# A change to a kernel

A Trainium2 kernel in Tile for eight cores. Each change is traced through the code before it is run; then its result is given, and at the end why.

## The inputs

From the reference program:

~~~python
D_MODEL = 1024
BATCH = 1
SEQ = 4096
DEPTH = 1
MIX_WIDTH = D_MODEL
A_WIDTH = MIX_WIDTH // 2
A_HEADS = 4
A_HEAD_DIM = A_WIDTH // A_HEADS
CHUNK = 128
CONV_K = 5
B_WIDTH = MIX_WIDTH - A_WIDTH
B_HEAD_DIM = 64
B_Q_HEADS = B_WIDTH // B_HEAD_DIM
B_KV_HEADS = 2
Q_PER_KV = B_Q_HEADS // B_KV_HEADS
WINDOW = 128
BLOCK = 128
N_BUCKETS = 32
MAX_DISTANCE = 128
EPS = 1e-6
NEG_INF = -1e30
IN_COLS = (2 * A_WIDTH + A_WIDTH + A_WIDTH + A_WIDTH + 4 * A_HEADS
           + B_WIDTH + 2 * B_KV_HEADS * B_HEAD_DIM + B_WIDTH)
kernel_name = 'hybrid_mlstm_swa_parallel_heads'
_drawn_inputs = setup_float32
def setup_float32(seed: int = 0) -> dict:
    key = jax.random.key(0)
    ks = jax.random.split(key, 12)
    f32 = jnp.float32
    x = jax.random.normal(ks[0], (BATCH, SEQ, D_MODEL), f32)
    norm_w = 1.0 + 0.02 * jax.random.normal(ks[1], (DEPTH, D_MODEL), f32)
    w_in = jax.random.normal(ks[2], (DEPTH, D_MODEL, IN_COLS), f32) * (D_MODEL ** -0.5)
    conv_w = jax.random.normal(ks[3], (DEPTH, CONV_K, 2 * A_WIDTH), f32) * (CONV_K ** -0.5)
    conv_b = 0.02 * jax.random.normal(ks[4], (DEPTH, 2 * A_WIDTH), f32)
    ig_b = 0.1 * jax.random.normal(ks[5], (DEPTH, 2 * A_HEADS), f32)
    fg_b = (jnp.tile(jnp.linspace(3.0, 6.0, A_HEADS, dtype=f32), 2)[None, :]
            + 0.1 * jax.random.normal(ks[6], (DEPTH, 2 * A_HEADS), f32))
    gate_b = jnp.concatenate([ig_b, fg_b], axis=-1)
    mhn_w = 1.0 + 0.02 * jax.random.normal(ks[7], (DEPTH, A_WIDTH), f32)
    sink = 0.5 * jax.random.normal(ks[8], (DEPTH, B_Q_HEADS), f32)
    rel_bias = 0.5 * jax.random.normal(ks[9], (N_BUCKETS, B_Q_HEADS), f32)
    w_out = jax.random.normal(ks[10], (DEPTH, MIX_WIDTH, D_MODEL), f32) * (MIX_WIDTH ** -0.5)
    final_norm_w = 1.0 + 0.02 * jax.random.normal(ks[11], (D_MODEL,), f32)
    return {'x': x, 'norm_w': norm_w, 'w_in': w_in, 'conv_w': conv_w, 'conv_b': conv_b,
            'gate_b': gate_b, 'mhn_w': mhn_w, 'sink': sink, 'rel_bias': rel_bias,
            'w_out': w_out, 'final_norm_w': final_norm_w}
def setup_float32(seed=0):
    import zlib
    import numpy as np
    out = dict(_drawn_inputs(seed))
    spreads = {}
    factors = {'norm_w': 3.337,
     'conv_b': 46.183,
     'mhn_w': 23.536,
     'sink': 64.0,
     'rel_bias': 3.081,
     'final_norm_w': 8.004}
    for name, (base, spread) in spreads.items():
        noise = np.random.default_rng([zlib.crc32(name.encode()), seed]).standard_normal(out[name].shape)
        drawn = base * np.exp(spread * noise) if base else spread * noise
        out[name] = jnp.asarray(drawn.astype(out[name].dtype))
    for name, factor in factors.items():
        out[name] = (out[name] * factor).astype(out[name].dtype)
    return out
def setup_inputs():
    return {k: jnp.asarray(v).astype(jnp.bfloat16) for k, v in setup_float32(0).items()}
~~~

## The kernel

This version passes the check below.

~~~python
import math
import ml_dtypes
import numpy as np
import concourse.bass as bass
import concourse.tile as tile
from concourse import mybir
from concourse.kernels.custom_comms.mesh import (
    tile_mesh_allgather_device,
    tile_mesh_alltoall_device,
)
F32 = mybir.dt.float32
BF = mybir.dt.bfloat16
AF = mybir.ActivationFunctionType
ALU = mybir.AluOpType
AX = mybir.AxisListType
GROUPS = [list(range(8))]
NEG = -1e30
EPS = 1e-6
LN2 = math.log(2.0)
LN_SCALE = -0.5 * math.log(128.0)
DBG = None
def input_shard_spec():
    return {}
def _bucket(rel):
    n = abs(rel)
    ret = 16 if rel > 0 else 0
    if n < 8:
        return ret + n
    starts = [8, 12, 16, 23, 32, 46, 64, 91]
    return ret + 7 + sum(1 for s in starts if n >= s)
def _consts():
    bf = np.zeros((128, 128 + 512 + 512 + 512 + 128), np.float32)
    bf[0, 1664:1792] = 1.0
    bf[64, 1664:1792] = 1.0
    bf[:, 0:128] = np.eye(128)
    s = np.arange(128)[:, None]
    t = np.arange(128)[None, :]
    bf[:, 128:640] = np.tile(np.where(s <= t, 0.0, NEG), (1, 4))
    bf[:, 640:1152] = np.tile(np.where(s >= t, 0.0, NEG), (1, 4))
    for d in range(512):
        rel = d - 255
        if d < 511 and abs(rel) <= 128:
            bf[_bucket(rel), 1152 + d] = 1.0
        else:
            bf[32, 1152 + d] = NEG
    f = np.zeros((128, 160), np.float32)
    f[:, 0:128] = np.eye(128)
    for p in range(128):
        half, q, r = p // 64, (p % 64) // 32, p % 32
        if r < 12:
            rep, h = r // 4, r % 4
            f[p, 128 + q * 4 + h] = 1.0
            if half == 0 and rep == 0:
                f[p, 136 + q * 4 + h] = 1.0
            f[p, 144] = -1.0 if rep >= 1 else 0.0
            f[p, 145] = -1.0 if rep >= 2 else 0.0
            f[p, 146 + (half * 8 + q * 4 + h) % 14] = 0.0
    g = np.zeros((128, 16), np.float32)
    for p in range(128):
        half, q, r = p // 64, (p % 64) // 32, p % 32
        if r < 12:
            g[p, half * 8 + q * 4 + r % 4] = 1.0
    f = np.concatenate([f[:, :146], g], axis=1)
    core = np.zeros((8, 128, 16), np.float32)
    for c in range(8):
        core[c, :, 0] = 1.0 if c > 0 else 0.0
        core[c, :, 1] = 1.0 if c < 7 else 0.0
        core[c, :, 2] = 0.0 if c > 0 else NEG
        core[c, :, 3] = 0.0 if c < 7 else NEG
        core[c, 0:32, 4 + c] = 1.0
        core[c, 32:64, 4 + 7 - c] = 1.0
        core[c, (c // 4) * 32 + c % 4, 12] = 1.0
        core[c, :, 13] = 1.0 if c < 4 else 0.0
        core[c, :, 14] = 0.0 if c < 4 else 1.0
    return bf.astype(ml_dtypes.bfloat16), f, core
def kernel(tc, ins, outs):
    nc = tc.nc
    cbf_np, cf_np, core_np = _consts()
    cbf_d = nc.inline_tensor(cbf_np, name="cbf")
    cf_d = nc.inline_tensor(cf_np, name="cf")
    core_d = nc.inline_tensor(core_np, name="corec")
    x = ins["x"][0]
    w_in = ins["w_in"][0]
    w_out = ins["w_out"][0]
    out = outs[0][0]
    import contextlib
    ET = mybir.EngineType
    es = contextlib.ExitStack()
    with es:
        cp = es.enter_context(tc.tile_pool(name="const", bufs=1, side="left"))
        pp = es.enter_context(tc.psum_pool(name="ps", bufs=1))
        dp = es.enter_context(tc.tile_pool(name="dr", bufs=1, space=bass.MemoryType.DRAM))
        e2s = contextlib.ExitStack()
        e2 = e2s.enter_context(tc.tile_pool(name="e2", bufs=1, side="left"))
        early = contextlib.ExitStack()
        ep = early.enter_context(tc.tile_pool(name="early", bufs=1, side="right"))
        es.enter_context(tc.manual_schedule(engines={ET.PE, ET.Activation, ET.DVE, ET.Pool}))
        NB = {"M": 4, "A": 2, "T": 1, "V": 1}
        def bank(shape, dt=F32, tag="M"):
            return pp.tile(shape, dt, tag=tag, name="bank" + tag, bufs=NB[tag])
        def dbg(name, ap):
            if DBG is None:
                return
            d = nc.dram_tensor(name, list(ap.shape), ap.dtype)
            nc.sync.dma_start(out=d[...], in_=ap)
            DBG[name] = 1
        clock = [0.0]
        def mm(out, lhsT, rhs, **kw):
            n = 1
            for d in rhs.shape[1:]:
                n *= d
            clock[0] += max(n, 56) / 1950.0
            return nc.tensor.matmul(out, lhsT, rhs, **kw)
        def tr(out, in_, idn):
            clock[0] += 0.066
            return nc.tensor.transpose(out, in_, idn)
        act = nc.scalar.activation
        vec = nc.vector
        flags = set()
        def need(flag):
            while flag not in flags:
                yield None
        def until(t):
            while clock[0] < t:
                yield None
        def run(streams, optional=()):
            st = [[0.0, n, g, r, True] for n, (g, r) in enumerate(streams)]
            st += [[0.0, 99 + n, g, r, False] for n, (g, r) in enumerate(optional)]
            now = 0.0
            while any(e[4] for e in st):
                progressed = False
                for e in sorted(st, key=lambda e: (e[0], e[1])):
                    try:
                        c = next(e[2])
                    except StopIteration:
                        st.remove(e)
                        progressed = True
                        break
                    if c is not None:
                        now = max(now, e[0])
                        e[0] += c / e[3]
                        progressed = True
                        break
                    e[0] = max(e[0], now + 1e-6)
                if not progressed:
                    clock[0] += 0.5
        pid = nc.sync.partition_id()
        xs = cp.tile([128, 6, 1024], BF, name="xs")
        for i in range(4):
            nc.sync.dma_start(out=xs[:, 1 + i, :], in_=x[bass.ds(pid * 512 + i * 128, 128), :])
        cbf = cp.tile([128, 1792], BF, name="cbf_s")
        cf = cp.tile([128, 162], F32, name="cf_s")
        pc = cp.tile([128, 16], F32, name="pc_s")
        prow = ep.tile([128, 128], BF, name="prow")
        nc.vector.memset(prow[:], 0.0)
        gb = cp.tile([128, 16], BF, name="gb")
        sinkb = cp.tile([128, 8], BF, name="sinkb")
        rb = cp.tile([64, 8], BF, name="rb")
        vec.memset(rb[:], 0.0)
        vec.memset(rb[32:33, :], 1.0)
        mhnb = cp.tile([128, 512], BF, name="mhnb")
        fnwb = cp.tile([128, 1024], BF, name="fnwb")
        nc.scalar.dma_start(out=cbf[:, 0:128], in_=cbf_d[:, 0:128])
        warm = cp.tile([128, 1], F32, name="warm")
        vec.memset(warm[:], 1.0)
        act(out=warm[:], in_=warm[:], func=AF.Exp)
        nc.gpsimd.dma_start(out=prow[0:40, :], in_=ins["conv_w"][0].rearrange("j (c p) -> (j c) p", p=128))
        nc.gpsimd.dma_start(out=prow[40:48, :], in_=ins["conv_b"][0].rearrange("(c p) -> c p", p=128))
        nc.gpsimd.dma_start(out=prow[48:56, :], in_=ins["norm_w"][0].rearrange("(c p) -> c p", p=128))
        nc.gpsimd.dma_start(out=rb[0:32, :], in_=ins["rel_bias"][:, :])
        def wload(c0, name="w", pool=e2, n=512, bufs=4):
            t = pool.tile([128, 8, n], BF, name=name, bufs=bufs)
            nc.sync.dma_start(out=t[:], in_=w_in[:, c0:c0 + n].rearrange("(k p) c -> p k c", p=128))
            return t
        wv = wload(1024)
        nc.sync.dma_start(out=cbf[:, 1152:1792], in_=cbf_d[:, 1152:1792])
        nc.sync.dma_start(out=cf[:], in_=cf_d[:, :])
        nc.sync.dma_start(out=pc[:], in_=core_d[bass.ds(pid, 1), :, :].rearrange("a p k -> (a p) k"))
        wg = wload(2560, "wg", ep, 16, 1)
        nc.sync.dma_start(out=xs[:, 0, :], in_=x[bass.ds((pid * 512 + 3968) % 4096, 128), :])
        nc.sync.dma_start(out=xs[:, 5, :], in_=x[bass.ds((pid * 512 + 512) % 4096, 128), :])
        nc.sync.dma_start(out=gb[:], in_=ins["gate_b"][0:1, :].to_broadcast([128, 16]))
        nc.sync.dma_start(out=sinkb[:], in_=ins["sink"][0:1, :].to_broadcast([128, 8]))
        wkvb = wload(3088, "wkvb", e2, 256, 1)
        wqb = wload(2576)
        ident = cbf[:, 0:128]
        identf = cf[:, 0:128]
        lnsc = cp.tile([128, 3], F32, name="lnsc")
        vec.memset(lnsc[:, 0:1], LN_SCALE - LN2)
        vec.memset(lnsc[:, 1:2], LN_SCALE - 2 * LN2)
        vec.memset(lnsc[:, 2:3], -LN2)
        onesf = cp.tile([64, 128], F32, name="onesf")
        vec.memset(onesf[:], 1.0)
        mhalf = cp.tile([128, 4], F32, name="mhalf")
        vec.memset(mhalf[:], -0.5)
        WG = ep.tile([128, 8, 128], BF, name="WG")
        vec.memset(WG[:], 0.0)
        LT = cp.tile([128, 512], BF, name="LT")
        vec.memset(LT[64:128, :], 1.0)
        LTc = cp.tile([128, 4, 128], BF, name="LTc")
        vec.memset(LTc[64:128, :, :], 1.0)
        RB = cp.tile([128, 512], BF, name="RB")
        vec.memset(RB[0:64, :], 1.0)
        vaug = cp.tile([128, 4, 4, 130], BF, name="vaug")
        vec.memset(vaug[:, :, :, 128:130], 1.0)
        z1 = ep.tile([64, 2], F32, name="z1")
        vec.memset(z1[:, 0:1], 0.0)
        vec.memset(z1[:, 1:2], 1.0)
        mo = cp.tile([64, 9], F32, name="mo")
        vec.memset(mo[:], 0.0)
        pprow = bank([128, 64], BF)
        tr(pprow[:], prow[0:64, :], cbf[0:64, 0:64])
        pcol = cp.tile([128, 64], F32, name="pcol")
        vec.tensor_copy(pcol[:], pprow[:])
        def rsqrt(dst, src, scale, eps):
            nc.gpsimd.tensor_scalar(out=dst, in0=src, scalar1=scale, scalar2=eps, op0=ALU.mult, op1=ALU.add)
            nc.gpsimd.tensor_tensor(out=dst, in0=dst, in1=mhalf[:, 0:dst.shape[1]], op=ALU.pow)
        ss = cp.tile([128, 6], F32, name="ss")
        rs = cp.tile([128, 6], F32, name="rs")
        hT = e2.tile([128, 8, 768], BF, name="hT")
        HM = 128
        hns = {}
        def norm_a(i):
            hn = ep.tile([128, 1024], BF, name="hn", bufs=4)
            hns[i] = hn
            act(out=hn[:], in_=xs[:, i, :], func=AF.Square, accum_out=ss[:, i:i + 1])
            rsqrt(rs[:, i:i + 1], ss[:, i:i + 1], 1.0 / 1024, EPS)
            if i == 0:
                vec.tensor_tensor(out=rs[:, 0:1], in0=rs[:, 0:1], in1=pc[:, 0:1], op=ALU.mult)
            if i == 5:
                vec.tensor_tensor(out=rs[:, 5:6], in0=rs[:, 5:6], in1=pc[:, 1:2], op=ALU.mult)
            vec.tensor_scalar(out=hn[:], in0=xs[:, i, :], scalar1=rs[:, i:i + 1], scalar2=None, op0=ALU.mult)
        def norm_b(i):
            pt = bank([128, 8, 128], BF, "A")
            for k in range(8):
                tr(pt[:, k, :], hns[i][:, k * 128:(k + 1) * 128], ident)
            vec.tensor_tensor(
                out=hT[:, :, i * 128:(i + 1) * 128], in0=pt[:],
                in1=pcol[:, 48:56].unsqueeze(2).to_broadcast([128, 8, 128]), op=ALU.mult)
        def vproj(c):
            pv = bank([128, 512])
            for k in range(8):
                mm(pv[:], hT[:, k, HM + c * 128:HM + (c + 1) * 128], wv[:, k, :], start=(k == 0), stop=(k == 7))
            act(out=vaug[:, c, :, 0:128], in_=pv[:].rearrange("p (h d) -> p h d", h=4), func=AF.Copy)
        diag = ep.tile([128, 40, 128], BF, name="diag")
        def diags(a, b):
            for i in range(a, b):
                ii = (i % 5) * 8 + (4, 5, 6, 7, 0, 1, 2, 3)[i // 5]
                nc.gpsimd.tensor_scalar(out=diag[:, ii, :], in0=ident, scalar1=pcol[:, ii:ii + 1], scalar2=0.0, op0=ALU.mult, op1=ALU.add)
        norm_a(1)
        norm_a(2)
        norm_b(1)
        norm_a(3)
        norm_b(2)
        norm_a(4)
        norm_b(3)
        diags(0, 20)
        vproj(0)
        prb = bank([8, 512])
        mm(prb[:], rb[:, 0:8], cbf[0:64, 1152:1664], start=True, stop=True)
        rbt = ep.tile([8, 512], BF, name="rbt")
        vec.tensor_copy(rbt[:], prb[:])
        tscr = dp.tile([8, 128, 512], BF, name="tscr")
        nc.sync.dma_start(out=tscr[:, :, :], in_=rbt[:].unsqueeze(1).to_broadcast([8, 128, 512]))
        wk = wload(512)
        Bm = cp.tile([128, 8, 384], BF, name="Bm")
        ta = tscr[:, :, :]
        nc.sync.dma_start(out=Bm[:], in_=bass.AP(ta.tensor, ta.offset + 127, [[511, 128], [65536, 8], [1, 384]]))
        wq = wload(0)
        nc.sync.dma_start(out=cbf[:, 128:1152], in_=cbf_d[:, 128:1152])
        nc.sync.dma_start(out=mhnb[:], in_=ins["mhn_w"][0:1, :].to_broadcast([128, 512]))
        nc.sync.dma_start(out=fnwb[:], in_=ins["final_norm_w"][:].unsqueeze(0).to_broadcast([128, 1024]))
        for half in range(2):
            for q in range(2):
                p0 = half * 64 + q * 32
                g0 = half * 8 + q * 4
                for r in range(3):
                    vec.tensor_copy(WG[:, :, p0 + r * 4:p0 + r * 4 + 4], wg[:, :, g0:g0 + 4])
        norm_b(4)
        norm_a(0)
        norm_a(5)
        diags(20, 40)
        gsel = cp.tile([128, 16], F32, name="gsel")
        vec.tensor_tensor(out=gsel[:], in0=gb[:], in1=cf[:, 146:162], op=ALU.mult)
        gbias = cp.tile([128, 1], F32, name="gbias")
        vec.tensor_reduce(out=gbias[:], in_=gsel[:], axis=AX.X, op=ALU.add)
        pg = bank([128, 512])
        for k in range(8):
            mm(pg[:], WG[:, k, :], hT[:, k, HM:HM + 512], start=(k == 0), stop=(k == 7))
        def rev(ap):
            return ap[:, ::-1]
        fv = ep.tile([128, 512], F32, name="fv")
        af = ep.tile([128, 512], F32, name="af")
        li = ep.tile([64, 512], F32, name="li")
        lf = ep.tile([64, 512], F32, name="lf")
        Fc = ep.tile([64, 512], F32, name="Fc")
        av = ep.tile([64, 512], F32, name="av")
        cm = ep.tile([64, 512], F32, name="cm")
        ab = cp.tile([64, 2], F32, name="ab")
        abg = cp.tile([64, 8, 2], F32, name="abg")
        def split3(outs_, v, n, tmp):
            t0 = ep.tile([64, n], BF, name="sp0" + tmp)
            e1 = ep.tile([64, n], F32, name="sp1" + tmp)
            t1 = ep.tile([64, n], BF, name="sp2" + tmp)
            c = n / 512.0
            vec.tensor_copy(t0[:], v)
            yield c
            vec.scalar_tensor_tensor(out=e1[:], in0=t0[:], scalar=cf[0:64, 144:145], in1=v, op0=ALU.mult, op1=ALU.add)
            yield c
            vec.tensor_copy(t1[:], e1[:])
            yield c
            for dst, a, b in outs_:
                vec.scalar_tensor_tensor(out=dst, in0=t1[a:b, :], scalar=cf[a:b, 145:146], in1=e1[a:b, :], op0=ALU.mult, op1=ALU.add)
                yield c
        vproj(1)
        act(out=fv[64:128, :], in_=pg[64:128, :], func=AF.Identity, bias=gbias[64:128, :])
        act(out=li[0:32, :], in_=pg[0:32, :], func=AF.Identity, bias=gbias[0:32, :])
        act(out=rev(li[32:64, :]), in_=pg[32:64, :], func=AF.Identity, bias=gbias[32:64, :])
        act(out=af[64:128, :], in_=fv[64:128, :], func=AF.Abs)
        act(out=af[64:128, :], in_=af[64:128, :], func=AF.Exp, scale=-1.0)
        act(out=af[64:128, :], in_=af[64:128, :], func=AF.Ln, bias=1.0)
        norm_b(0)
        norm_b(5)
        vproj(2)
        vproj(3)
        Mx = cp.tile([64, 513], F32, name="Mx")
        Mv = Mx[:, 1:513]
        Mc = Mx[:, 0:512:128]
        Me = Mx[:, 128:513:128]
        ddb = cp.tile([128, 8], F32, name="ddb")
        dlb = cp.tile([128, 8, 8], F32, name="dlb")
        Wt = cp.tile([128, 4, 2, 4], F32, name="Wt")
        FL = cp.tile([128, 4, 2, 4], F32, name="FL")
        def gate_chain():
            vec.scalar_tensor_tensor(out=lf[0:32, :], in0=fv[64:96, :], scalar=0.0, in1=af[64:96, :], op0=ALU.min, op1=ALU.subtract)
            vec.scalar_tensor_tensor(out=rev(lf[32:64, :]), in0=fv[96:128, :], scalar=0.0, in1=af[96:128, :], op0=ALU.min, op1=ALU.subtract)
            yield 1
            vec.tensor_tensor_scan(out=Fc[:], data0=z1[:, 1:2].to_broadcast([64, 512]), data1=lf[:], initial=0.0, op0=ALU.mult, op1=ALU.add)
            yield 1
            vec.tensor_tensor(out=av[:], in0=li[:], in1=Fc[:], op=ALU.subtract)
            vec.tensor_copy(ab[:, 1:2], Fc[:, 511:512])
            yield 1
            vec.tensor_tensor_scan(out=cm[:], data0=av[:], data1=z1[:, 0:1].to_broadcast([64, 512]), initial=-3.0e38, op0=ALU.max, op1=ALU.add)
            vec.tensor_copy(ab[:, 0:1], cm[:, 511:512])
            tile_mesh_allgather_device(tc, abg[:], ab[:], "R p f -> S p R f", replica_groups=GROUPS)
            t0 = clock[0]
            yield 1
            yield from split3([(LT[0:32, :], 0, 32), (rev(LT[32:64, :]), 32, 64)], av[:], 512, "w")
            yield from until(t0 + 10)
            abo = cp.tile([64, 8, 2], F32, name="abo")
            vec.tensor_copy(abo[0:32, :, :], abg[0:32, :, :])
            vec.tensor_copy(abo[32:64, ::-1, :], abg[32:64, :, :])
            vec.tensor_tensor_scan(out=mo[:, 1:9], data0=abo[:, :, 0], data1=abo[:, :, 1], initial=0.0, op0=ALU.max, op1=ALU.add)
            mo2 = cp.tile([64, 8], F32, name="mo2")
            vec.tensor_tensor(out=mo2[:], in0=mo[:, 0:8], in1=pc[0:64, 4:12], op=ALU.mult)
            vec.tensor_reduce(out=Mx[:, 0:1], in_=mo2[:], axis=AX.X, op=ALU.add)
            vec.tensor_scalar(out=Mx[:, 1:513], in0=cm[:], scalar1=Mx[:, 0:1], scalar2=None, op0=ALU.max)
            yield 1
            dd = cp.tile([64, 8], F32, name="dd")
            vec.tensor_tensor(out=dd[:], in0=mo[:, 0:8], in1=abo[:, :, 1], op=ALU.add)
            vec.tensor_tensor(out=dd[:], in0=dd[:], in1=mo[:, 1:9], op=ALU.subtract)
            dl = cp.tile([64, 8], F32, name="dl")
            vec.tensor_tensor(out=dl[:, 0:4], in0=Mc, in1=Me, op=ALU.subtract)
            vec.tensor_scalar(out=dl[:, 4:8], in0=Mc, scalar1=-1.0, scalar2=Mx[:, 0:1], op0=ALU.mult, op1=ALU.add)
            act(out=dd[:], in_=dd[:], func=AF.Exp)
            act(out=dl[:], in_=dl[:], func=AF.Exp)
            yield 1
            TW = ep.tile([128, 512], F32, name="TW")
            for a, b in ((0, 32), (32, 64)):
                f = rev if a else (lambda t: t)
                vec.tensor_tensor(
                    out=f(TW[a:b, :]).rearrange("p (c t) -> p c t", c=4), in0=av[a:b, :].rearrange("p (c t) -> p c t", c=4),
                    in1=Me[a:b, :].unsqueeze(2).to_broadcast([32, 4, 128]), op=ALU.subtract)
                yield 1
                vec.tensor_tensor(out=f(TW[64 + a:64 + b, :]), in0=Fc[a:b, :], in1=Mv[a:b, :], op=ALU.add)
                yield 1
            vec.tensor_scalar(out=dd[:], in0=dd[:], scalar1=pc[0:64, 12:13], scalar2=None, op0=ALU.mult)
            dlm = cp.tile([64, 8, 8], F32, name="dlm")
            vec.tensor_tensor(
                out=dlm[:], in0=dl[:].unsqueeze(1).to_broadcast([64, 8, 8]),
                in1=cf[0:64, 136:144].unsqueeze(2).to_broadcast([64, 8, 8]), op=ALU.mult)
            yield 1
            ptw = bank([128, 4, 128])
            for c in range(4):
                tr(ptw[:, c, :], TW[:, c * 128:(c + 1) * 128], identf)
            pdl = bank([128, 72])
            mm(pdl[:, 0:64], onesf[:], dlm[:].rearrange("p a b -> p (a b)"), start=True, stop=True)
            mm(pdl[:, 64:72], onesf[:], dd[:], start=True, stop=True)
            pv4 = ptw[:].rearrange("p c (g r) -> p c g r", r=32)
            for q in range(2):
                act(out=Wt[:, :, q, :], in_=pv4[:, :, q, 0:4], func=AF.Exp, bias=lnsc[:, 0:1])
                act(out=FL[:, :, q, :], in_=pv4[:, :, 2 + q, 0:4], func=AF.Exp, scale=-1.0)
            vec.tensor_copy(dlb[:].rearrange("p a b -> p (a b)"), pdl[:, 0:64])
            vec.tensor_copy(ddb[:], pdl[:, 64:72])
            flags.add("weights")
            yield 2
            nM = ep.tile([64, 512], F32, name="nM")
            vec.tensor_scalar(out=nM[:], in0=Mv, scalar1=-1.0, scalar2=None, op0=ALU.mult)
            yield 1
            yield from split3([(RB[64:96, :], 0, 32), (rev(RB[96:128, :]), 32, 64)], nM[:], 512, "w")
            Mcs = cp.tile([64, 4], BF, name="Mcs")
            yield from split3([(Mcs[0:32, :], 0, 32), (rev(Mcs[32:64, :]), 32, 64)], Mc, 4, "c")
            vec.tensor_copy(LTc[0:64, :, :], Mcs[:].unsqueeze(2).to_broadcast([64, 4, 128]))
            flags.add("gates")
            yield 1
        kbT = cp.tile([128, 768], BF, name="kbT")
        vb = cp.tile([128, 6, 2, 64], BF, name="vb")
        qbT = cp.tile([128, 4, 512], BF, name="qbT")
        negt = cp.tile([128, 2, 128], BF, name="negt")
        sinkf = cp.tile([128, 8], F32, name="sinkf")
        nsink = cp.tile([128, 8], F32, name="nsink")
        def attn_proj():
            for half in range(2):
                pq = bank([128, 384])
                for k in range(8):
                    mm(pq[:], wkvb[:, k, 0:128], hT[:, k, half * 384:(half + 1) * 384], start=(k == 0), stop=(k == 7))
                act(out=kbT[:, half * 384:(half + 1) * 384], in_=pq[:], func=AF.Copy)
                yield 1.6
            for ct in range(4):
                pq = bank([128, 512])
                for k in range(8):
                    mm(pq[:], wqb[:, k, ct * 128:(ct + 1) * 128], hT[:, k, HM:HM + 512], start=(k == 0), stop=(k == 7))
                for e in range(2):
                    g, j = (2 * ct + e) // 4, (2 * ct + e) % 4
                    act(out=qbT[g * 64:(g + 1) * 64, j, :], in_=pq[e * 64:(e + 1) * 64, :], func=AF.Copy, scale=0.125)
                yield 2.1
            for i in range(6):
                pq = bank([128, 128])
                for k in range(8):
                    mm(pq[:], hT[:, k, i * 128:(i + 1) * 128], wkvb[:, k, 128:256], start=(k == 0), stop=(k == 7))
                vec.tensor_copy(vb[:, i, :, :], pq[:].rearrange("p (g d) -> p g d", g=2))
                yield 0.5
            for e in range(2):
                vec.tensor_copy(negt[:, e, :], pc[:, 2 + e:3 + e].to_broadcast([128, 128]))
            vec.tensor_scalar(out=sinkf[:], in0=sinkb[:], scalar1=LN2, scalar2=None, op0=ALU.add)
            vec.tensor_scalar(out=nsink[:], in0=sinkb[:], scalar1=-1.0, scalar2=None, op0=ALU.mult)
            yield 0.1
        chain = gate_chain()
        run([(attn_proj(), 1.0)], [(chain, 1.0)])
        qkT = cp.tile([128, 8, 512], BF, name="qkT")
        def conv(ct, pre):
            pcv = bank([128, 512])
            for j in range(5):
                mm(pcv[:], diag[:, j * 8 + ct, :], pre[:, j:j + 512], start=(j == 0), stop=False)
            mm(pcv[:], prow[:, :], ident[:, 40 + ct:41 + ct].to_broadcast([128, 512]), start=False, stop=True)
            th = ep.tile([128, 512], F32, name="thc", bufs=2)
            act(out=th[:], in_=pcv[:], func=AF.Tanh, scale=0.5)
            vec.scalar_tensor_tensor(out=qkT[:, ct, :], in0=th[:], scalar=1.0, in1=pcv[:], op0=ALU.add, op1=ALU.mult)
        def qk_proj():
            prev = None
            for ct in (4, 5, 6, 7, 0, 1, 2, 3):
                wt = wq if ct < 4 else wk
                w0 = (ct % 4) * 128
                pre = ep.tile([128, 516], BF, name="qkpre", bufs=3)
                for half in range(2):
                    pq = bank([128, 258])
                    for k in range(8):
                        mm(pq[:], wt[:, k, w0:w0 + 128], hT[:, k, 126 + half * 258:126 + (half + 1) * 258], start=(k == 0), stop=(k == 7))
                    act(out=pre[:, half * 258:(half + 1) * 258], in_=pq[:], func=AF.Copy)
                    yield 1.06
                if prev is not None:
                    conv(*prev)
                    if prev[0] == 7:
                        flags.add("kconv")
                    yield 1.56
                prev = (ct, pre)
            conv(*prev)
            yield 1.56
        wp = cp
        yb = cp.tile([128, 4, 512], BF, name="yb")
        def attention():
            live = {}
            blk = {}
            pts = {}
            for t in range(18):
                if t < 16:
                    b, j = t // 4, t % 4
                    if j == 0:
                        blk[b] = (wp.tile([128, 8], F32, name="nm", bufs=2), wp.tile([128, 8], F32, name="sm", bufs=2))
                    nm, sm = blk[b]
                    Ps = []
                    for g in range(2):
                        gs = slice(g * 64, (g + 1) * 64)
                        h = g * 4 + j
                        ps = bank([128, 384], F32, "A")
                        edge = b in (0, 3)
                        mm(ps[:], qbT[gs, j, b * 128:(b + 1) * 128], kbT[gs, b * 128:b * 128 + 384], start=True, stop=not edge)
                        if edge:
                            e0 = 0 if b == 0 else 256
                            mm(ps[:, e0:e0 + 128], cbf[gs, 1664:1792], negt[gs, 0 if b == 0 else 1, :], start=False, stop=True)
                        sb = wp.tile([128, 384], F32, name="sb", bufs=3)
                        vec.tensor_tensor_reduce(out=sb[:], in0=ps[:], in1=Bm[:, h, :], scale=-1.0, scalar=nsink[:, h:h + 1], op0=ALU.add, op1=ALU.min, accum_out=nm[:, h:h + 1])
                        P = wp.tile([128, 384], BF, name="P", bufs=4)
                        act(out=P[:], in_=sb[:], func=AF.Exp, bias=nm[:, h:h + 1], scale=-1.0, accum_out=sm[:, h:h + 1])
                        Ps.append(P)
                    live[t] = Ps
                yield 0.33
                if 1 <= t <= 16:
                    pT = bank([128, 2, 3, 128], BF, "T")
                    for g in range(2):
                        for kt in range(3):
                            tr(pT[:, g, kt, :], live[t - 1][g][:, kt * 128:(kt + 1) * 128], ident)
                    PTb = wp.tile([128, 2, 3, 128], BF, name="PTb", bufs=2)
                    if t % 3 == 0:
                        act(out=PTb[:], in_=pT[:], func=AF.Copy)
                    else:
                        vec.tensor_copy(PTb[:], pT[:])
                    pts[t - 1] = PTb
                yield 0.33
                if t >= 2:
                    b, j = (t - 2) // 4, (t - 2) % 4
                    if j == 0:
                        pv = bank([128, 8, 64], F32, "V")
                    for g in range(2):
                        for kt in range(3):
                            mm(pv[:, g * 4 + j, :], pts[t - 2][:, g, kt, :], vb[:, b + kt, g, :], start=(kt == 0), stop=(kt == 2))
                    if j == 3:
                        nm, sm = blk[b]
                        esk = wp.tile([128, 8], F32, name="esk", bufs=2)
                        vec.tensor_tensor(out=esk[:], in0=sinkf[:], in1=nm[:], op=ALU.add)
                        act(out=esk[:], in_=esk[:], func=AF.Exp)
                        rd = wp.tile([128, 8], F32, name="rd", bufs=2)
                        vec.scalar_tensor_tensor(out=rd[:], in0=sm[:], scalar=2.0, in1=esk[:], op0=ALU.mult, op1=ALU.add)
                        vec.reciprocal(out=rd[:], in_=rd[:])
                        vec.tensor_tensor(
                            out=yb[:, b, :].rearrange("p (h d) -> p h d", h=8), in0=pv[:],
                            in1=rd[:].unsqueeze(2).to_broadcast([128, 8, 64]), op=ALU.mult)
                        flags.add(("yb", b))
                yield 0.33
        kw = cp.tile([128, 2, 4, 4, 128], BF, name="kw")
        Lst = cp.tile([128, 8, 4, 130], BF, name="Lst")
        Cin = cp.tile([128, 8, 130], BF, name="Cin")
        Sst = cp.tile([128, 8, 130], BF, name="Sst")
        exch = []
        def states():
            vec.memset(Sst[:, :, 128:130], 0.0)
            yield from need("kconv")
            yield from need("weights")
            for hp in range(2):
                pk = bank([128, 2, 4, 128], BF)
                for hh in range(2):
                    for c in range(4):
                        tr(pk[:, hh, c, :], qkT[:, 4 + hp * 2 + hh, c * 128:(c + 1) * 128], ident)
                yield 0.5
                for hh in range(2):
                    for d in range(2):
                        h = hp * 2 + hh
                        vec.tensor_tensor(
                            out=kw[:, d, h, :, :], in0=pk[:, hh, :, :],
                            in1=Wt[:, :, d, h].unsqueeze(2).to_broadcast([128, 4, 128]), op=ALU.mult)
                    yield 0.5
            for h in range(4):
                for d in range(2):
                    hd = d * 4 + h
                    order = (0, 1, 2, 3) if d == 0 else (3, 2, 1, 0)
                    pu = [bank([128, 2, 256]) for _ in range(2)]
                    for i, c in enumerate(order):
                        mm(pu[i // 2][:, i % 2, 0:129], kw[:, d, h, c, :], vaug[:, c, h, 0:129], start=True, stop=True)
                    prev = None
                    for i, c in enumerate(order):
                        u = pu[i // 2][:, i % 2, 0:129]
                        dst = Sst[:, hd, 0:129] if i == 3 else Lst[:, hd, order[i + 1], 0:129]
                        if i == 0:
                            act(out=dst, in_=u, func=AF.Copy)
                        else:
                            vec.scalar_tensor_tensor(out=dst, in0=prev, scalar=dlb[:, hd, i:i + 1], in1=u, op0=ALU.mult, op1=ALU.add)
                        prev = dst
                    yield 0.6
            Sx = cp.tile([128, 8, 130], BF, name="Sx")
            tile_mesh_alltoall_device(tc, Sx[:], Sst[:], replica_groups=GROUPS)
            exch.append((Sx, clock[0] + 11))
            yield 0.1
        attn = attention()
        run([(qk_proj(), 1.0), (chain, 1.2), (states(), 0.5)], [(attn, 0.3)])
        early.close()
        wo = wload(1536)
        wz = wload(2048)
        wzb = wload(3344)
        wt_o = []
        for half in range(2):
            t = cp.tile([128, 8, 512], BF, name="wout%d" % half)
            nc.sync.dma_start(out=t[:], in_=w_out[:, half * 512:(half + 1) * 512].rearrange("(k p) c -> p k c", p=128))
            wt_o.append(t)
        mp = es.enter_context(tc.tile_pool(name="mid", bufs=1, side="right", reuse_waits="tile"))
        to = mp.tile([128, 4, 512], BF, name="to")
        sza = mp.tile([128, 4, 512], BF, name="sza")
        szb = mp.tile([128, 4, 512], BF, name="szb")
        PT = mp.tile([128, 8, 512], BF, name="PT")
        qsl = mp.tile([128, 8, 512], BF, name="qsl")
        def gates_out():
            vec.tensor_scalar(out=mhnb[:], in0=mhnb[:], scalar1=0.5, scalar2=None, op0=ALU.mult)
            for wt, dst in ((wo, to), (wz, sza), (wzb, szb)):
                for c in range(4):
                    pz = bank([128, 512])
                    for k in range(8):
                        mm(pz[:], hT[:, k, HM + c * 128:HM + (c + 1) * 128], wt[:, k, :], start=(k == 0), stop=(k == 7))
                    if dst is to:
                        act(out=to[:, c, :], in_=pz[:], func=AF.Tanh, scale=0.5)
                    else:
                        th = mp.tile([128, 512], F32, name="th", bufs=2)
                        act(out=th[:], in_=pz[:], func=AF.Tanh, scale=0.5)
                        vec.scalar_tensor_tensor(out=dst[:, c, :], in0=th[:], scalar=1.0, in1=pz[:], op0=ALU.add, op1=ALU.mult)
                        if dst is sza:
                            nc.gpsimd.tensor_tensor(out=sza[:, c, :], in0=sza[:, c, :], in1=mhnb[:], op=ALU.mult)
                    yield 2.1
        def scan():
            Sx, t0 = exch[0]
            yield from until(t0)
            G = mp.tile([128, 9, 130], F32, name="G")
            vec.memset(G[:, 0, :], 0.0)
            vec.tensor_scalar(out=G[:, 1:9, :], in0=Sx[:], scalar1=pc[:, 13:14], scalar2=None, op0=ALU.mult)
            vec.scalar_tensor_tensor(out=G[:, 1:9, :], in0=Sx[:, ::-1, :], scalar=pc[:, 14:15], in1=G[:, 1:9, :], op0=ALU.mult, op1=ALU.add)
            yield 1
            for i in range(7):
                vec.scalar_tensor_tensor(out=G[:, i + 1, :], in0=G[:, i, :], scalar=ddb[:, i:i + 1], in1=G[:, i + 1, :], op0=ALU.mult, op1=ALU.add)
                yield 0.5
            Cs = mp.tile([128, 8, 130], BF, name="Cs")
            vec.tensor_scalar(out=Cs[:], in0=G[:, 0:8, :], scalar1=pc[:, 13:14], scalar2=None, op0=ALU.mult)
            vec.scalar_tensor_tensor(out=Cs[:], in0=G[:, 7::-1, :], scalar=pc[:, 14:15], in1=Cs[:], op0=ALU.mult, op1=ALU.add)
            tile_mesh_alltoall_device(tc, Cin[:], Cs[:], replica_groups=GROUPS)
            exch.append(clock[0] + 11)
            yield 0.5
        def decays():
            def rt(hd):
                t = mp.tile([128, 512], BF, name="RT", bufs=2)
                vec.tensor_scalar(out=t[:], in0=RB[:], scalar1=cf[:, 128 + hd:129 + hd], scalar2=None, op0=ALU.mult)
                return t
            order = [(h, d) for h in range(4) for d in range(2)]
            nxt = rt(0)
            late = []
            for n, (h, d) in enumerate(order):
                hd = d * 4 + h
                if d == 0:
                    pqk = bank([128, 512])
                    for c in range(4):
                        mm(pqk[:, c * 128:(c + 1) * 128], qkT[:, 4 + h, c * 128:(c + 1) * 128], qkT[:, h, c * 128:(c + 1) * 128], start=True, stop=True)
                    qk = mp.tile([128, 512], BF, name="qk", bufs=2)
                    act(out=qk[:], in_=pqk[:], func=AF.Copy)
                RT = nxt
                pe = bank([128, 512])
                mm(pe[:], ident, cbf[:, 128 + d * 512:640 + d * 512], start=True, stop=False, skip_group_check=True)
                for c in range(4):
                    sl = slice(c * 128, (c + 1) * 128)
                    mm(pe[:, sl], LT[:, sl], RT[:, sl], start=False, stop=True, skip_group_check=True)
                E = mp.tile([128, 512], BF, name="E", bufs=2)
                act(out=E[:], in_=pe[:], func=AF.Exp, bias=lnsc[:, 1:2])
                for f in late:
                    f()
                late = []
                if n < 7:
                    h1, d1 = order[n + 1]
                    nxt = rt(d1 * 4 + h1)
                yield 0.7
                pl = bank([128, 512])
                for c in range(4):
                    sl = slice(c * 128, (c + 1) * 128)
                    mm(pl[:, sl], LTc[:, c, :], RT[:, sl], start=True, stop=True)
                El = mp.tile([128, 512], BF, name="El", bufs=2)
                act(out=El[:], in_=pl[:], func=AF.Exp, bias=lnsc[:, 2:3])
                vec.tensor_tensor(out=PT[:, hd, :], in0=E[:], in1=qk[:], op=ALU.mult)
                late.append(lambda El=El, hd=hd, h=h: vec.tensor_tensor(out=qsl[:, hd, :], in0=El[:], in1=qkT[:, h, :], op=ALU.mult))
                yield 0.4
            for f in late:
                f()
            flags.add("decays")
        def merge(b):
            for hd in range(8):
                i = b if hd < 4 else 3 - b
                if i:
                    t = Lst[:, hd, b, 0:129]
                    vec.scalar_tensor_tensor(out=t, in0=Cin[:, hd, 0:129], scalar=dlb[:, hd, 4 + i:5 + i], in1=t, op0=ALU.mult, op1=ALU.add)
                    if hd % 2:
                        yield 0.3
        yas = {}
        def mlstm():
            yield from need("decays")
            while len(exch) < 2:
                yield None
            yield from until(exch[1])
            for b in range(4):
                yield from merge(b)
                nmr = []
                den = mp.tile([128, 2, 4], F32, name="den", bufs=2)
                for d in range(2):
                    for hp in range(2):
                        pn = bank([128, 2, 256], F32, "M" if hp else "A")
                        for hh in range(2):
                            h = hp * 2 + hh
                            hd = d * 4 + h
                            o = pn[:, hh, 0:129]
                            first = b == (0 if d == 0 else 3)
                            st = Cin[:, hd, 0:129] if first else Lst[:, hd, b, 0:129]
                            mm(o, PT[:, hd, b * 128:(b + 1) * 128], vaug[:, b, h, 0:129], start=True, stop=False)
                            mm(o, qsl[:, hd, b * 128:(b + 1) * 128], st, start=False, stop=True)
                        vec.tensor_copy(den[:, d, hp * 2:hp * 2 + 2], pn[:, :, 128])
                        nmr.append(pn)
                    yield 0.6
                rden = mp.tile([128, 2, 4], F32, name="rden", bufs=2)
                vec.scalar_tensor_tensor(out=den[:], in0=den[:], scalar=-1.0, in1=den[:], op0=ALU.mult, op1=ALU.max)
                vec.tensor_tensor(out=den[:], in0=den[:], in1=FL[:, b, :, :], op=ALU.max)
                vec.reciprocal(out=rden[:], in_=den[:])
                hs = mp.tile([128, 4, 128], BF, name="hs", bufs=2)
                for h in range(4):
                    tf = mp.tile([128, 128], F32, name="tf", bufs=2)
                    act(out=tf[:], in_=nmr[h // 2][:, h % 2, 0:128], func=AF.Copy, scale=rden[:, 0, h:h + 1])
                    vec.scalar_tensor_tensor(out=hs[:, h, :], in0=nmr[2 + h // 2][:, h % 2, 0:128], scalar=rden[:, 1, h:h + 1], in1=tf[:], op0=ALU.mult, op1=ALU.add)
                yield 0.6
                h2 = mp.tile([128, 4, 128], BF, name="h2", bufs=2)
                vec.scalar_tensor_tensor(out=h2[:].rearrange("p h d -> p (h d)"), in0=to[:, b, :], scalar=1.0, in1=hs[:].rearrange("p h d -> p (h d)"), op0=ALU.add, op1=ALU.mult)
                sq = mp.tile([128, 4], F32, name="sq", bufs=2)
                for h in range(4):
                    jk = mp.tile([128, 128], BF, name="jk", bufs=2)
                    act(out=jk[:], in_=h2[:, h, :], func=AF.Square, accum_out=sq[:, h:h + 1])
                rh = mp.tile([128, 4], F32, name="rh", bufs=2)
                rsqrt(rh[:], sq[:], 1.0 / 128, 4.0 * EPS)
                yield 0.6
                vec.tensor_tensor(out=h2[:], in0=h2[:], in1=rh[:].unsqueeze(2).to_broadcast([128, 4, 128]), op=ALU.mult)
                ya = sza[:, b, :]
                vec.tensor_tensor(out=ya, in0=h2[:].rearrange("p h d -> p (h d)"), in1=sza[:, b, :], op=ALU.mult)
                yas[b] = ya
                flags.add(("ya", b))
                yield 0.6
        def outputs():
            for b in range(4):
                yield from need(("ya", b))
                vec.tensor_tensor(out=yb[:, b, :], in0=yb[:, b, :], in1=szb[:, b, :], op=ALU.mult)
                py = bank([128, 8, 128], BF, "T")
                for k in range(4):
                    tr(py[:, 4 + k, :], yb[:, b, k * 128:(k + 1) * 128], ident)
                yield 0.3
                for k in range(4):
                    tr(py[:, k, :], yas[b][:, k * 128:(k + 1) * 128], ident)
                yT = wp2.tile([128, 8, 128], BF, name="yT")
                act(out=yT[:], in_=py[:], func=AF.Copy)
                yield 0.3
                r = wp2.tile([128, 1024], F32, name="r")
                fs = wp2.tile([128, 1], F32, name="fs")
                for half in range(2):
                    po = bank([128, 512], F32, ("V", "M")[half])
                    for k in range(8):
                        mm(po[:], yT[:, k, :], wt_o[half][:, k, :], start=(k == 0), stop=(k == 7))
                    vec.tensor_tensor(out=r[:, half * 512:(half + 1) * 512], in0=po[:], in1=xs[:, 1 + b, half * 512:(half + 1) * 512], op=ALU.add)
                    yield 2.1
                mine = wp2.tile([128, 1024], BF, name="mine")
                act(out=mine[:], in_=r[:], func=AF.Square, accum_out=fs[:])
                fr = wp2.tile([128, 1], F32, name="fr")
                rsqrt(fr[:], fs[:], 1.0 / 1024, EPS)
                yield 0.2
                vec.scalar_tensor_tensor(out=mine[:], in0=r[:], scalar=fr[:], in1=fnwb[:], op0=ALU.mult, op1=ALU.mult)
                every = lp.tile([128, 8, 1024], BF, name="every", bufs=2)
                tile_mesh_allgather_device(tc, every[:], mine[:], "R p f -> S p R f", replica_groups=GROUPS)
                nc.sync.dma_start(
                    out=out[:, :].rearrange("(r b p) f -> b p r f", r=8, b=4)[b], in_=every[:])
                yield 0.2
        ml = mlstm()
        run([(gates_out(), 1.0), (attn, 0.45), (decays(), 0.4), (scan(), 1.0), (ml, 0.5)])
        e2s.close()
        lp = es.enter_context(tc.tile_pool(name="late", bufs=1, side="left", reuse_waits="tile"))
        wp2 = es.enter_context(tc.tile_pool(name="work", bufs=2, side="left", reuse_waits="tile"))
        run([(outputs(), 1.0)])
~~~

## The check

Each version is built for the chip and then run in the instruction-level simulator with its race detector on. The run must end, and the outputs must be finite and agree with the reference within bounds. A version can fail by a data race, a semaphore race, a deadlock, NaN or inf, wrong values, a read of memory that it has not written, or a refusal by the build. The simulator fills memory that was never written with NaN and refuses most reads of bytes that still belong to an earlier tile. Tile gives a tile its slot at its first write; tiles of one tag take their slots in the order in which the code first writes them, while other ready work may be reordered; a deadlock over slots is found when the kernel is built. The race detector takes semaphore waits and drains, with what follows from them, as order. Queue order serves between TensorE's matmuls and transposes, except in the row-tile case below; on another engine it does not order a compute instruction's write after an earlier compute instruction's read, whatever the distance. It also counts as data races, when nothing orders them, two engines on one PSUM bank and 32-partition quadrant, reads included; two matmuls from different row tiles of one tiling mode into one bank and quadrant; and two Pool instructions in which different Q7 cores both read or both write the same 16 partitions, the cores being counted from each operand's start partition. A wait on an engine's compute instruction covers its earlier compute instructions. Most reads of SBUF or PSUM bytes last written under another tensor's name are refused, padding included.

## Change 1, to the kernel above

~~~diff
--- before.py
+++ after.py
@@ -501,7 +501,7 @@
                         for kt in range(3):
                             tr(pT[:, g, kt, :], live[t - 1][g][:, kt * 128:(kt + 1) * 128], ident)
                     PTb = wp.tile([128, 2, 3, 128], BF, name="PTb", bufs=2)
-                    if t % 3 == 0:
+                    if t % 2 == 0:
                         act(out=PTb[:], in_=pT[:], func=AF.Copy)
                     else:
                         vec.tensor_copy(PTb[:], pT[:])
@@ -571,7 +571,7 @@
             exch.append((Sx, clock[0] + 11))
             yield 0.1
         attn = attention()
-        run([(qk_proj(), 1.0), (chain, 1.2), (states(), 0.5)], [(attn, 0.3)])
+        run([(qk_proj(), 1.0), (chain, 1.2), (states(), 1.0)], [(attn, 0.25)])
         early.close()
         wo = wload(1536)
         wz = wload(2048)
@@ -602,20 +602,24 @@
                         vec.scalar_tensor_tensor(out=dst[:, c, :], in0=th[:], scalar=1.0, in1=pz[:], op0=ALU.add, op1=ALU.mult)
                         if dst is sza:
                             nc.gpsimd.tensor_tensor(out=sza[:, c, :], in0=sza[:, c, :], in1=mhnb[:], op=ALU.mult)
+                    flags.add((dst is to, dst is sza, c))
                     yield 2.1
+                    if dst is szb:
+                        yield from need(("yb", c))
+                        nc.gpsimd.tensor_tensor(out=yb[:, c, :], in0=yb[:, c, :], in1=szb[:, c, :], op=ALU.mult)
         def scan():
             Sx, t0 = exch[0]
             yield from until(t0)
             G = mp.tile([128, 9, 130], F32, name="G")
             vec.memset(G[:, 0, :], 0.0)
-            vec.tensor_scalar(out=G[:, 1:9, :], in0=Sx[:], scalar1=pc[:, 13:14], scalar2=None, op0=ALU.mult)
+            act(out=G[:, 1:9, :], in_=Sx[:], func=AF.Copy, scale=pc[:, 13:14])
             vec.scalar_tensor_tensor(out=G[:, 1:9, :], in0=Sx[:, ::-1, :], scalar=pc[:, 14:15], in1=G[:, 1:9, :], op0=ALU.mult, op1=ALU.add)
             yield 1
             for i in range(7):
                 vec.scalar_tensor_tensor(out=G[:, i + 1, :], in0=G[:, i, :], scalar=ddb[:, i:i + 1], in1=G[:, i + 1, :], op0=ALU.mult, op1=ALU.add)
                 yield 0.5
             Cs = mp.tile([128, 8, 130], BF, name="Cs")
-            vec.tensor_scalar(out=Cs[:], in0=G[:, 0:8, :], scalar1=pc[:, 13:14], scalar2=None, op0=ALU.mult)
+            act(out=Cs[:], in_=G[:, 0:8, :], func=AF.Copy, scale=pc[:, 13:14])
             vec.scalar_tensor_tensor(out=Cs[:], in0=G[:, 7::-1, :], scalar=pc[:, 14:15], in1=Cs[:], op0=ALU.mult, op1=ALU.add)
             tile_mesh_alltoall_device(tc, Cin[:], Cs[:], replica_groups=GROUPS)
             exch.append(clock[0] + 11)
@@ -705,6 +709,7 @@
                     act(out=tf[:], in_=nmr[h // 2][:, h % 2, 0:128], func=AF.Copy, scale=rden[:, 0, h:h + 1])
                     vec.scalar_tensor_tensor(out=hs[:, h, :], in0=nmr[2 + h // 2][:, h % 2, 0:128], scalar=rden[:, 1, h:h + 1], in1=tf[:], op0=ALU.mult, op1=ALU.add)
                 yield 0.6
+                yield from need((True, False, b))
                 h2 = mp.tile([128, 4, 128], BF, name="h2", bufs=2)
                 vec.scalar_tensor_tensor(out=h2[:].rearrange("p h d -> p (h d)"), in0=to[:, b, :], scalar=1.0, in1=hs[:].rearrange("p h d -> p (h d)"), op0=ALU.add, op1=ALU.mult)
                 sq = mp.tile([128, 4], F32, name="sq", bufs=2)
@@ -715,46 +720,59 @@
                 rsqrt(rh[:], sq[:], 1.0 / 128, 4.0 * EPS)
                 yield 0.6
                 vec.tensor_tensor(out=h2[:], in0=h2[:], in1=rh[:].unsqueeze(2).to_broadcast([128, 4, 128]), op=ALU.mult)
+                yield from need((False, True, b))
                 ya = sza[:, b, :]
                 vec.tensor_tensor(out=ya, in0=h2[:].rearrange("p h d -> p (h d)"), in1=sza[:, b, :], op=ALU.mult)
                 yas[b] = ya
                 flags.add(("ya", b))
                 yield 0.6
         def outputs():
-            for b in range(4):
+            yT, rr, mines = {}, {}, {}
+            def pre(b):
                 yield from need(("ya", b))
-                vec.tensor_tensor(out=yb[:, b, :], in0=yb[:, b, :], in1=szb[:, b, :], op=ALU.mult)
                 py = bank([128, 8, 128], BF, "T")
                 for k in range(4):
                     tr(py[:, 4 + k, :], yb[:, b, k * 128:(k + 1) * 128], ident)
-                yield 0.3
                 for k in range(4):
                     tr(py[:, k, :], yas[b][:, k * 128:(k + 1) * 128], ident)
-                yT = wp2.tile([128, 8, 128], BF, name="yT")
-                act(out=yT[:], in_=py[:], func=AF.Copy)
-                yield 0.3
-                r = wp2.tile([128, 1024], F32, name="r")
-                fs = wp2.tile([128, 1], F32, name="fs")
-                for half in range(2):
-                    po = bank([128, 512], F32, ("V", "M")[half])
-                    for k in range(8):
-                        mm(po[:], yT[:, k, :], wt_o[half][:, k, :], start=(k == 0), stop=(k == 7))
-                    vec.tensor_tensor(out=r[:, half * 512:(half + 1) * 512], in0=po[:], in1=xs[:, 1 + b, half * 512:(half + 1) * 512], op=ALU.add)
-                    yield 2.1
-                mine = wp2.tile([128, 1024], BF, name="mine")
-                act(out=mine[:], in_=r[:], func=AF.Square, accum_out=fs[:])
-                fr = wp2.tile([128, 1], F32, name="fr")
-                rsqrt(fr[:], fs[:], 1.0 / 1024, EPS)
-                yield 0.2
-                vec.scalar_tensor_tensor(out=mine[:], in0=r[:], scalar=fr[:], in1=fnwb[:], op0=ALU.mult, op1=ALU.mult)
+                yT[b] = wp2.tile([128, 8, 128], BF, name="yT")
+                act(out=yT[b][:], in_=py[:], func=AF.Copy)
+                yield 0.5
+            def main(b, half):
+                if half == 0:
+                    rr[b] = wp2.tile([128, 1024], F32, name="r")
+                r = rr[b]
+                po = bank([128, 512], F32, ("V", "M")[half])
+                for k in range(8):
+                    mm(po[:], yT[b][:, k, :], wt_o[half][:, k, :], start=(k == 0), stop=(k == 7))
+                vec.tensor_tensor(out=r[:, half * 512:(half + 1) * 512], in0=po[:], in1=xs[:, 1 + b, half * 512:(half + 1) * 512], op=ALU.add)
+                if half == 1:
+                    fs = wp2.tile([128, 1], F32, name="fs")
+                    mines[b] = (wp2.tile([128, 1024], BF, name="mine"), wp2.tile([128, 1], F32, name="fr"))
+                    act(out=mines[b][0][:], in_=r[:], func=AF.Square, accum_out=fs[:])
+                    rsqrt(mines[b][1][:], fs[:], 1.0 / 1024, EPS)
+                yield 2.1
+            def post(b):
+                mine, fr = mines[b]
+                vec.scalar_tensor_tensor(out=mine[:], in0=rr[b][:], scalar=fr[:], in1=fnwb[:], op0=ALU.mult, op1=ALU.mult)
                 every = lp.tile([128, 8, 1024], BF, name="every", bufs=2)
                 tile_mesh_allgather_device(tc, every[:], mine[:], "R p f -> S p R f", replica_groups=GROUPS)
                 nc.sync.dma_start(
                     out=out[:, :].rearrange("(r b p) f -> b p r f", r=8, b=4)[b], in_=every[:])
                 yield 0.2
+            yield from pre(0)
+            for b in range(4):
+                yield from main(b, 0)
+                if b:
+                    yield from post(b - 1)
+                if b < 3:
+                    yield from pre(b + 1)
+                yield from main(b, 1)
+            yield from post(3)
         ml = mlstm()
-        run([(gates_out(), 1.0), (attn, 0.45), (decays(), 0.4), (scan(), 1.0), (ml, 0.5)])
+        gout = gates_out()
+        run([(attn, 0.45), (decays(), 0.45), (scan(), 1.0), (gout, 0.6)], [(ml, 1.0)])
         e2s.close()
         lp = es.enter_context(tc.tile_pool(name="late", bufs=1, side="left", reuse_waits="tile"))
         wp2 = es.enter_context(tc.tile_pool(name="work", bufs=2, side="left", reuse_waits="tile"))
-        run([(outputs(), 1.0)])
+        run([(outputs(), 1.0), (ml, 1.0)])
~~~

### Trace

**1. Hunks in order.**
- `attention`: the PTb copy goes to ACT when `t % 2 == 0` (was `% 3`). Touches bank T, tag PTb (2 slots).
- First long `run`: states rate 0.5→1.0, attn 0.3→0.25.
- `gates_out`: adds flags `(dst is to, dst is sza, c)`, and after the szb yield a Pool multiply of `yb[:, c, :]`.
- `scan`: two `vec.tensor_scalar` become `act(... AF.Copy, scale=pc[:, 13:14])`, on G and Cs.
- `mlstm`: two new `need`s.
- `outputs`: split into pre/main/post. Tags yT, r, fs, mine, fr (2 slots), banks T, V, M. The DVE multiply of yb is gone.
- Last runs: gout at 0.6, decays at 0.45, ml optional at 1.0 and offered again in the final run.

**2. PTb.** The tile is still written once per t and read one t later by `pts[t - 2]`. Slot t reuses slot t-2, whose PE reads are emitted in phase 2 of t-1, before phase 1 of t. Only the engine changes. ACT may read bf16 PSUM, and the old code already did so for some t.

**3. How far attention gets in run 1.** Emission order fixes PE, ACT, DVE and Pool order, so a slot wait on a later-emitted read could close a cycle. qk_proj emits conv(7) and the flag "kconv" at 2.12 + 3×3.68 + 2.12 = 15.28 and ends at 8×2.12 + 8×1.56 = 29.44. The chain's "weights" comes well before 15. States cost 3.0 + 4.8 + 0.1 = 7.9, ending near 23.2. Attention steps cost 0.33/0.25 = 1.32, so steps 0 to 22 are emitted (22×1.32 = 29.04), 23 in all. At the old rate about 29 were.

**4. Can attention and ml cross on tag A (2 banks)?** mlstm holds two A banks (`hp == 0`, d = 0 and 1) until the `tf` reads two yields later. An attention `ps` emitted while both are held would wait on reads that are emitted later on ACT and DVE, behind the instructions that need this `ps`: a deadlock. In run 2 ml begins at `need("decays")`. Decays take 8×(0.7+0.4)/0.45 = 19.56. Attention steps cost 0.733; the last A allocation is t = 15, step 45, emitted at (45−23)×0.733 = 16.1. Up to four fewer earlier steps would still leave it before 19.56. From t = 16 on, attention takes only T and V. The cycle does not form.

**5. Tag M (4 banks).** ml's two M banks live about 1.2 units. Decays have ended by then; gout takes one M bank per 2.1/0.6 = 3.5 units, so at most one falls in the window. That makes three of four. In run 1, `pk` is held over two 0.5 yields, now 1.0 unit instead of 2.0; qk_proj can emit at most about two M tiles in that span, again short of four. The faster states shorten the hold.

**6. New flags: can a `need` wait for ever?** Keys are (True, False, c) for `to`, (False, True, c) for sza, (False, False, c) for szb, the first two matching the `need`s. The sza flag is added after the Pool multiply by mhnb is emitted, so its reader follows the complete value. gout emits `to` at 0 to 10.5 and sza at 14 to 24.5. `need(("yb", c))` first comes after 28, while attention's last step is at 30×0.733 = 22.0; attn is a required stream in any case. ml, about 4 units a block from 19.6, should end near 36; gout ends at 42. If ml lasted longer, the final run resumes it, and if it ended, `next` on it raises StopIteration and the entry is removed.

**7. Does every yb block get multiplied exactly once, before its transposes?** The multiply follows the 2.1 yield for c = 0..3. After c = 3 the generator resumes, multiplies, then ends; gout is required, so run 2 cannot stop earlier. `pre` runs only in the next run. Operands are SBUF bf16, start partition 0 on all sides, so Pool's cores keep their own partitions. No PSUM is involved, as the Trainium skill's GPSIMD page requires.

**8. scan on ACT.** ScalarE takes a `[128,1]` pointer scale; mlstm uses the same form with `rden`. Shapes: G[:, 1:9, :] and Sx are [128, 8, 130]; G[:, 0:8, :] and Cs also. G[:, 0] is memset by DVE. Sx column 129 comes from the zeroed Sst columns 128:130. Values are finite, with scale 0 or 1. The next DVE instruction reads G or Cs written by ACT; Tile generates the semaphore for that cross-engine pair. Cs reads G after the seven DVE updates, in emission order, with a tracked dependency.

**9. outputs slots.** Sequence: pre0, main(0,0), pre1, main(0,1), main(1,0), post0, pre2, main(1,1), main(2,0), post1, pre3, main(2,1), main(3,0), post2, main(3,1), post3.
- yT[2] takes yT[0]'s slot after main(0,1): its readers are emitted.
- r[2] takes r[0]'s slot after post0.
- mine[2] and fr[2], in main(2,1), come after post0, and the allgather reading mine[0] is emitted there too.
- fs is read by Pool in the same step that writes it.
- V and M banks are read in the step that fills them; T likewise by `act(out=yT[b][:]...)`.
- post(b-1) keeps the `every` order 0..3. The output index `[b]` is unchanged.

The body of the mesh helpers is not printed; call order and buffers are the same.

**10. Pool closing and first reads.** e2 holds hT and weights; all gout matmuls are emitted before `e2s.close()`. A remaining ml would touch only cp and mp. yT, rr and mines are filled before use; `yas[b]` precedes the "ya" flag. No tag grows, so space is unchanged.

**11. Weighing.** No ordering, shape or slot fault was found. The riskiest access is ml's hold on the two A banks beside attention's `ps`. It is closed by `yield from need("decays")`, which at 19.6 falls after the last `ps` at 16.1. The remaining doubt is in the schedule arithmetic and the unseen collectives. The forecast is that the version passes.

Verdict before the run: it passes the check (chance of passing: 84 in 100).

### Result

The version passed the check.

## Why change 1 passed

A near version read memory that it had not written, or went out of bounds:

~~~text
concourse.bass_interp.WorkerFailure: Worker process crashed during simulation: 1 (exit code 1), 2 (exit code 1), 3 (exit code 1), 4 (exit code 1), 5 (exit code 1), 6 (exit code 1), 7 (exit code 1), 8 (exit code 1)
Worker 1 raised RuntimeError: Attempt to read data for sbuf tensor szb_1223 (id: 160) accessed memory that's potentially conflicting with
- diag_182 (line 245, id: 35)
(The other workers' errors are in this exception's `raised`, and on stderr.)
~~~

From that version to this one:

~~~diff
--- before.py
+++ after.py
@@ -603,5 +603,9 @@
                         if dst is sza:
                             nc.gpsimd.tensor_tensor(out=sza[:, c, :], in0=sza[:, c, :], in1=mhnb[:], op=ALU.mult)
+                    flags.add((dst is to, dst is sza, c))
                     yield 2.1
+                    if dst is szb:
+                        yield from need(("yb", c))
+                        nc.gpsimd.tensor_tensor(out=yb[:, c, :], in0=yb[:, c, :], in1=szb[:, c, :], op=ALU.mult)
         def scan():
             Sx, t0 = exch[0]
@@ -706,4 +710,5 @@
                     vec.scalar_tensor_tensor(out=hs[:, h, :], in0=nmr[2 + h // 2][:, h % 2, 0:128], scalar=rden[:, 1, h:h + 1], in1=tf[:], op0=ALU.mult, op1=ALU.add)
                 yield 0.6
+                yield from need((True, False, b))
                 h2 = mp.tile([128, 4, 128], BF, name="h2", bufs=2)
                 vec.scalar_tensor_tensor(out=h2[:].rearrange("p h d -> p (h d)"), in0=to[:, b, :], scalar=1.0, in1=hs[:].rearrange("p h d -> p (h d)"), op0=ALU.add, op1=ALU.mult)
@@ -716,8 +721,8 @@
                 yield 0.6
                 vec.tensor_tensor(out=h2[:], in0=h2[:], in1=rh[:].unsqueeze(2).to_broadcast([128, 4, 128]), op=ALU.mult)
+                yield from need((False, True, b))
                 ya = sza[:, b, :]
                 vec.tensor_tensor(out=ya, in0=h2[:].rearrange("p h d -> p (h d)"), in1=sza[:, b, :], op=ALU.mult)
                 yas[b] = ya
-                nc.gpsimd.tensor_tensor(out=yb[:, b, :], in0=yb[:, b, :], in1=szb[:, b, :], op=ALU.mult)
                 flags.add(("ya", b))
                 yield 0.6
~~~

The change slows `gates_out` to rate 0.6 and makes `ml` an optional stream at 1.0, so the gated tiles may be read before they are written. The easiest place to break is `szb`, which `gates_out` fills last. By the rates, its blocks are emitted at 28, 31.5, 35 and 38.5, while `ml` can start once decays end at 19.56 and then needs 3.6 for block 0.

The near version multiplied `yb[:, b, :]` by `szb[:, b, :]` inside `mlstm`, with no flag. Its message names a read of `szb_1223` on bytes that still belong to `diag_182`, a tile of the closed early pool. So the read was issued before any write of those bytes: Tile orders accesses as the code emits them and cannot wait for a write that comes later.

This version moves that multiply into `gates_out`, after the `scalar_tensor_tensor` that writes the same block and the `yield 2.1`, behind `need(("yb", c))`. All four multiplies are emitted before `outputs` starts, because `gout` is required. The added `need((True, False, b))` and `need((False, True, b))` hold `to` and `sza` in the same way. By these rates both are written in time, so those two needs are a guard.

The deciding rule is from the message and the stated check; the emission order is from the code.

On a chip. No chip run of this version is shown, and a pass in the simulator leaves that open.

The trace in hindsight. Step 7 decided it, together with step 6: the multiply follows the write of its block in `gates_out`, and `gout` must finish before `outputs`. Step 7 asked about the transposes and not about the first write of `szb`. Step 11 therefore ranked "ml's hold on the two A banks" as riskiest, while the near version broke on `szb`.

False: step 10, "a remaining ml would touch only cp and mp". `mlstm` also takes PSUM banks, `bank([128, 2, 256], F32, "M" if hp else "A")`.

The other numbers recount: 23 attention steps, 16.1 against 19.56, and 42 for `gout`. The pass settles the doubts over slot cycles and over the collectives, whose bodies step 9 left open, in the simulator.

To carry over. When a change reorders or re-rates interleaved generator streams in such a kernel, check for each tile written in one stream and read in another that a flag, placement in the writer's stream, or a required writer stream that ends in an earlier `run` emits the write before the read.
